# A change to a kernel

A Trainium2 kernel in raw Bass. Each change is traced through the code before it is run; then its result is given, and at the end why.

## The inputs

From the reference program:

~~~python
D_MODEL = 1024
BATCH = 1
SEQ = 256
DEPTH = 2
GRID_W = 64
CTX_LEN = 256
EPS = 1e-6
ROPE_THETA = 10000.0
Q_BLOCK = 128
D_MIX = D_MODEL
DA_HEADS = 4
DA_QK = 32
DA_V = 2 * DA_QK
DA_WIDTH = DA_HEADS * DA_V
DA_IN = 2 * DA_HEADS * 2 * DA_QK + DA_HEADS * DA_V
SSD_HEADS = 8
SSD_P = 64
SSD_INNER = SSD_HEADS * SSD_P
SSD_GROUPS = 2
SSD_STATE = 64
SSD_CONV = 3
SSD_CHUNK = 128
SSD_CONV_DIM = SSD_INNER + 2 * SSD_GROUPS * SSD_STATE
SSD_IN = SSD_INNER + SSD_CONV_DIM + 2 * SSD_HEADS
MLA_HEADS = 4
MLA_Q_RANK = 256
MLA_KV_RANK = 128
MLA_NOPE = 64
MLA_ROPE = 32
MLA_V = 64
MLA_WIDTH = MLA_HEADS * MLA_V
MLA_IN = MLA_Q_RANK + MLA_KV_RANK + MLA_ROPE
MLA_SCALE = (MLA_NOPE + MLA_ROPE) ** -0.5
IN_WIDTH = DA_IN + SSD_IN + MLA_IN
N_EXPERTS = 16
N_GROUPS = 4
TOP_K = 2
D_EXPERT = 512
kernel_name = 'hybrid_dit_diffattn_ssd_mla_moe'
~~~

The reference program's inputs, by name, type and shape:

~~~text
x: float32 [1, 256, 1024]
c: float32 [1, 1024]
ctx: float32 [1, 256, 1024]
c_ctx: float32 [1024]
norm_mix_g: float32 [2, 1024]
norm_ffn_g: float32 [2, 1024]
w_mod: float32 [2, 1024, 6144]
b_mod: float32 [2, 6144]
w_in: float32 [2, 1024, 2480]
w_out: float32 [2, 1024, 1024]
da_lambda: float32 [2, 4, 32]
da_subln_g: float32 [2, 64]
ssd_conv_w: float32 [2, 3, 768]
ssd_conv_b: float32 [2, 768]
ssd_dt_bias: float32 [2, 2, 8]
ssd_a_log: float32 [2, 2, 8]
ssd_d: float32 [2, 8]
ssd_norm_g: float32 [2, 512]
mla_q_norm_g: float32 [2, 256]
mla_kv_norm_g: float32 [2, 128]
mla_w_uq: float32 [2, 256, 384]
mla_w_ukv: float32 [2, 128, 512]
router_w: float32 [1024, 16]
router_bias: float32 [16]
exp_w_gate: float32 [2, 16, 1024, 512]
exp_w_up: float32 [2, 16, 1024, 512]
exp_w_down: float32 [2, 16, 512, 1024]
final_norm_g: float32 [1024]
~~~

## The kernel

This version passes the check below. Parts that the changes do not touch are left out, as marked.

~~~python
import math
from contextlib import ExitStack
import numpy as np
import concourse.bass as bass
from concourse import mybir
ALU = mybir.AluOpType
ACT = mybir.ActivationFunctionType
F32 = mybir.dt.float32
I32 = mybir.dt.int32
BF16 = mybir.dt.bfloat16
AX = mybir.AxisListType
P = 128
DM = 1024
KT = DM // P
NCTX, NLAT = 256, 256
T = NCTX + NLAT
TT = T // P
DEPTH = 2
GRID_W = 64
EPS = 1e-6
DA_H, DA_QK, DA_V = 4, 32, 64
SSD_H, SSD_P, SSD_N, SSD_INNER = 8, 64, 64, 512
# ... lines 23 to 35 left out
C_ID, C_MF, C_MB, C_ROT, C_COS, C_SIN, C_MROT, C_MCOS, C_MSIN, C_PE, C_PG, C_IOTA, C_TOK, NCONST = (
    0, 128, 256, 384, 512, 768, 1024, 1152, 1408, 1664, 1680, 1684, 1812, 1816)
RING = 4
SLOT = 4096
HALF = DM // 2
BLOCK = 64
X_BUFFERS = 4
HEAVY = [8, 4]
FIXED = 2
PAIRS = 3
ROWS = 6144
# ... lines 47 to 53 stand in the diff
    c = np.zeros((P, NCONST), np.float32)
    i = np.arange(P)
    c[:, C_ID:C_ID + P] = np.eye(P)
    c[:, C_MF:C_MF + P] = i[:, None] <= i[None, :]
    c[:, C_MB:C_MB + P] = i[:, None] >= i[None, :]
    half = DA_QK // 2
# ... lines 60 to 64 left out
    rows = NLAT // GRID_W
    row = np.repeat(np.arange(rows), GRID_W).astype(np.float32)
    col = np.tile(np.arange(GRID_W), rows).astype(np.float32)
# ... lines 68 to 115 left out
def z_after(layer, n):
    tiles = {1: 0, 3: 1, 5: 2} if layer == 0 else {1: 2, 3: 3}
    return tiles.get(n)
# ... lines 119 to 125 left out
def hybrid_dit_kernel(nc, consts, x, c, ctx, c_ctx, norm_mix_g, norm_ffn_g, w_mod, b_mod, w_in, w_out, da_lambda,
# ... lines 127 to 129 left out
    with ExitStack() as stack:
        def sb(name, *shape, dtype=F32):
            return stack.enter_context(nc.sbuf_tensor(name, list(shape), dtype))
        sems = {}
        def S(name, layer=None):
            key = name if layer is None else f"{name}_{layer}"
            if key not in sems:
                sems[key] = stack.enter_context(nc.semaphore(key))
            return sems[key]
        FIRST_T = [0, 2]
        cst = sb("cst", P, NCONST)
        ident = cst[:, C_ID:C_ID + P]
        tri = [cst[:, C_MF:C_MF + P], cst[:, C_MB:C_MB + P]]
        ones = sb("ones", P, P)
# ... lines 144 to 156 left out
        rstd = sb("rstd", P, T)
        small = sb("small", P, 64)
# ... lines 159 to 183 left out
        ew = take(2 * 1024).rearrange("p (d h i) -> p d h i", d=2, i=P)
        xdt = take(2 * 512).rearrange("p (d n) -> p d n", d=2)
        gm = take(512).rearrange("p (d g i) -> p d g i", d=2, i=P)
        y_acc = take(512)
        y_two = take(512)
        y_skip = take(512)
# ... lines 190 to 195 stand in the diff
        sc = take(64 * 12).rearrange("p (k n) -> p k n", n=64)
        assert at[0] <= 21760, at[0]
        probs = take(3072, tmp_at).rearrange("p (b m k) -> p b m k", b=3, m=2)
        probs_t = take(1024, tmp_at + 3072).rearrange("p (b k q) -> p b k q", b=2, q=P)
        stats = take(4 * 64, tmp_at + 4096).rearrange("p (s u m) -> p s u m", s=4, m=2)
        o_sb = take(512, tmp_at + 4352).rearrange("p (k n) -> p k n", n=256)
# ... lines 202 to 228 left out
        ps = stack.enter_context(nc.psum_tensor("ps", [P, 8, 512], F32))
# ... lines 230 to 236 left out
        after = [("in", 1, n, 0) for n in ("x", "bcv", "dtm", "qk", "z")] + [("out", 1, n, 0) for n in range(2)]
# ... lines 238 to 267 left out
        def turned_probs(n, nk):
            return ps[:, 6 if nk == NCTX else 6 + n % 2, :]
        def mod_in_attention(layer, s):
            return int(layer == 0 and 2 <= s < 2 + MODS_LEFT)
# ... lines 272 to 297 left out
        def _(pe):
# ... lines 299 to 302 left out
            def open_bank(name):
# ... lines 304 to 307 left out
                return ps[:, i % 2, :]
# ... lines 309 to 312 left out
            def tr(dst, src):
                n = src.shape[0]
                return nc.tensor.transpose(dst, src, ident[0:n, 0:n])
            def modulation(part):
                l, g, kk = part
                group = DEPTH_GROUPS * l + g
                bank = ps[:, MOD_BANK, :]
                if kk == 4:
                    pe.wait_ge(S("modrow_ready"), group + 1)
                    for s in range(4):
                        last = tr(bank[:, P * s:P * s + P], modrow[:, P * s:P * s + P])
# ... lines 324 to 336 left out
            def spare(n):
                for k in range(mod_done[0], min(mod_done[0] + n, len(MOD_PARTS))):
                    modulation(MOD_PARTS[k])
                mod_done[0] += n
# ... lines 341 to 360 left out
            def token_major(name, w, n, width, tiles):
                bank = open_bank(name)
                for i, t in enumerate(tiles):
# ... lines 364 to 395 left out
            def turn_steps(l):
                read_back(f"kr{l}")
                bank = open_bank(f"dt{l}")
                for t in range(TT):
                    last = tr(bank[:, 16 * t:16 * t + 16], rstd[0:16, P * t:P * t + P])
# ... lines 401 to 436 left out
            def rotate(l):
# ... lines 438 to 444 left out
                for hh in range(DA_H):
# ... lines 446 to 449 left out
                    spare(1)
# ... lines 451 to 455 left out
                spare(1)
            def scan_start(l):
                pe.wait_ge(S("xbc_ready"), 6 * l + 6)
                for t in range(TT):
                    bank = open_bank(f"xs{l}{t}")
                    for m in range(4):
                        last = tr(bank[:, P * m:P * m + P], xbc[:, m, P * t:P * t + P])
                    close_bank(last)
                bank = open_bank(f"btok{l}")
                for t in range(TT):
                    last = tr(bank[:, P * t:P * t + P], xbc[:, 4, P * t:P * t + P])
# ... lines 467 to 469 left out
                for d in range(2):
                    nc.tensor.matmul(bank[:, 32 * d:32 * d + 32], tri[d], sc[:, 2, 32 * d:32 * d + 32], start=True,
                                     stop=True)
                close_bank(nc.tensor.matmul(bank[:, 64:128], ones[:, :], sc[:, 2, :], start=True, stop=True))
# ... lines 474 to 484 left out
            def scan_tiles(l):
                tiles = range(FIRST_T[l], TT)
                def scores(i):
                    t = tiles[i]
                    for g in range(2):
                        bank = open_bank(f"cb{l}{t}{g}")
# ... lines 491 to 517 stand in the diff
                        pe.wait_ge(S("y_banks_read", l), i)
                    for d in range(2):
                        pe.wait_ge(S("xdt_ready"), 2 * tiles_before(l) + 2 * i + d + 1)
                        pe.wait_ge(S("w_ready", l), 2 * i + d + 1)
                        for hh in range(SSD_H):
                            last = nc.tensor.matmul(ps[:, 4, 64 * hh:64 * hh + 64], ews[i % 2][d][:, hh, :],
                                                    xdt_of(i, d)[:, 64 * hh:64 * hh + 64], start=(d == 0 and hh == 0),
                                                    stop=(d == 1 and hh == 7), skip_group_check=True)
                        for g in range(2):
                            r = slice(64 * g, 64 * g + 64)
# ... lines 528 to 538 stand in the diff
                before, groups_before = units0 * l, units0 // DA_H * l
                pe.wait_ge(S("roped"), l + 1)
                for s in range(len(units) - DA_H + LAG_TURN + 1):
                    if s == 1:
                        pe.wait_ge(S("y_banks_read", l), TT - FIRST_T[l])
                    if s == 2:
                        y_transposes(l, TT - 1, TT - FIRST_T[l])
                    if s == 3:
                        pe.wait_ge(evacuated, len(entry))
                    if s < len(units):
# ... lines 549 to 552 left out
                        if kind == "da":
                            r0 = 64 * (hh % 2)
                            for m in range(2):
                                r = slice(r0 + 32 * m, r0 + 32 * m + 32)
                                last = nc.tensor.matmul(ps[:, pair + m, 0:nk], qk[r, hh // 2, P * t:P * t + P],
                                                        qk[r, 2 + hh // 2, 0:nk], start=True, stop=True)
                        else:
                            last = nc.tensor.matmul(ps[:, pair, 0:nk], qm[0:HD, hh, P * t:P * t + P],
                                                    km[0:HD, hh, 0:nk], start=True, stop=True)
                        last.then_inc(S("scores_done"), 1)
                    spare(mod_in_attention(l, s))
                    n = s - 2
                    if 0 <= n < len(units):
# ... lines 566 to 576 left out
                        for k in range(nk // P):
                            last = tr(turned_probs(n, nk)[:, P * k:P * k + P], probs[:, n % 3, 0, P * k:P * k + P])
                        last.then_inc(S("probs_turned"), 1)
                    n = s - 3
                    if 0 <= n < len(units):
# ... lines 582 to 587 left out
                        for k in range(nk // P):
                            last = nc.tensor.matmul(ps[:, g % 2, 64 * hh:64 * hh + 64], probs_t[:, n % 2, k, :],
# ... lines 590 to 593 left out
                    if g is not None:
                        pe.wait_ge(S("o_ready"), groups_before + g + 1)
                        for m in range(2):
                            last = tr(ps[:, g % 2, 256 + P * m:256 + P * m + P],
# ... lines 598 to 612 left out
            def router(l):
# ... lines 614 to 622 left out
                for t in range(FIRST_T[l], TT):
                    last = tr(bank[:, NE * t:NE * t + NE], rstd[0:NE, P * t:P * t + P])
                close_bank(last)
            def to_rows(l):
                for t in range(FIRST_T[l], TT):
                    for half in range(2):
# ... lines 629 to 631 left out
                        for m in range(4):
                            last = tr(ps[:, 2 + half, P * m:P * m + P], u[:, 4 * half + m, P * t:P * t + P])
                        last.then_inc(S("ut_turned"), 1)
            def places(l):
                tiles = range(FIRST_T[l], TT)
# ... lines 637 to 639 left out
                for t in tiles:
# ... lines 641 to 645 left out
                for t in tiles:
# ... lines 647 to 649 left out
            def experts(l):
# ... lines 651 to 654 left out
                with pe.Fori(0, n_more + 1) as p:
                    def turn_x(b):
# ... lines 657 to 660 left out
                        for j in range(4):
                            last = tr(ps[:, 4, P * j:P * j + P], x_blk[:, b % X_BUFFERS, P * j:P * j + P])
# ... lines 663 to 778 left out
        def _(dve):
            step = Tally(S("vector_step"))
            read = Tally(evacuated)
            def link(ins):
                dve.wait_ge(step.sem, step.by(ins))
# ... lines 784 to 792 left out
            tt, ts, stt = v.tensor_tensor, v.tensor_scalar, v.scalar_tensor_tensor
            def modulation(part):
                l, g, kk = part
                group = DEPTH_GROUPS * l + g
                if kk == 3:
                    dve.wait_ge(S("mod_chunk_used"), 4 * group + 4)
                    v.tensor_copy(modrow[:, :], ps[:, MOD_BANK, :]).then_inc(S("modrow_ready"), 1)
# ... lines 800 to 802 left out
                tt(mod[:, l, 16 * g:16 * g + 16, :].rearrange("p (j s) c -> p j s c", s=4),
                   ps[:, MOD_BANK, :].rearrange("p (s j r) -> p j s r", s=4, j=4)[:, :, :, 0:2],
                   vec[:, l, 16 * g:16 * g + 16].rearrange("p (j s) -> p j s", s=4).unsqueeze(3)
                   .to_broadcast([P, 4, 4, 2]), ALU.add).then_inc(S("mod_placed"), 1)
# ... lines 807 to 813 left out
            def spare(n):
                for k in range(mod_done[0], min(mod_done[0] + n, len(MOD_PARTS))):
                    modulation(MOD_PARTS[k])
                mod_done[0] += n
# ... lines 818 to 828 left out
            def norm(name, c0):
# ... lines 830 to 834 left out
                for k in range(KT):
                    if name == "0mix" and k == 2:
                        spare(1)
                    tt(u[:, k, c0:T], h[:, k, c0:T], rstd[:, c0:T], ALU.mult).then_inc(S("u_scaled"), 1)
            def project(l):
# ... lines 840 to 855 left out
                v.tensor_copy(rstd[0:16, :], bank[0:16, :])
                emptied(v.tensor_copy(km[NOPE:HD, 0, :], bank[NOPE:HD, :]))
            def take_steps(l):
# ... lines 859 to 861 left out
                emptied(tt(sc[:, 0, :].rearrange("p (d t h) -> p d t h", d=2, t=TT), bank,
                           bcast[:, l, B_DTB:B_DTB + 16].rearrange("p (d h) -> p d h", d=2).unsqueeze(2)
                           .to_broadcast([P, 2, TT, SSD_H]), ALU.add))
# ... lines 865 to 869 left out
            def latents_mean(l):
                c0 = P * FIRST_T[l]
                bank = claim(f"cqms{l}")
                emptied(ts(r_lat[:, 0, c0:T], bank[:, 0:T - c0], DM / QR, EPS, ALU.mult, ALU.add))
                bank = claim(f"ckvms{l}")
                emptied(ts(r_lat[:, 1, :], bank, DM / KVR, EPS, ALU.mult, ALU.add))
# ... lines 876 to 892 left out
            def rope(dst, bank, cos, sin, r):
                emptied(tt(rope_tmp[r, :], bank[r, 0:NLAT], sin[r, :], ALU.mult))
                link(tt(dst, dst, cos[r, :], ALU.mult))
                own_read()
                link(tt(dst, dst, rope_tmp[r, :], ALU.add))
            def rotate(l):
# ... lines 899 to 903 left out
                for hh in range(DA_H):
                    rope(qm[0:HD, hh, NCTX:T], claim(f"qmrot{l}{hh}"), cst[:, C_MCOS:C_MCOS + NLAT],
                         cst[:, C_MSIN:C_MSIN + NLAT], slice(0, HD))
                    spare(1)
                rope(km[NOPE:HD, 0, NCTX:T], claim(f"krrot{l}"), cos, sin, slice(NOPE, HD))
                spare(1)
                v.tensor_copy(km[NOPE:HD, 1:4, :], km[NOPE:HD, 0:1, :].to_broadcast([ROPE, 3, T])).then_inc(
                    S("roped"), 1)
            def steps_start(l):
                stt(sc[:, 1, :], sc[:, 0, :], -1.0, sc[:, 0, :], ALU.mult, ALU.max).then_inc(S("dt_abs"), 1)
            def steps_one(l):
                dve.wait_ge(S("dt_exp"), 2 * l + 1)
                ts(sc[:, 3, :], sc[:, 2, :], 1.0, None, ALU.add).then_inc(S("dt_u"), 1)
            def steps_end(l):
                dve.wait_ge(S("dt_u"), l + 1)
                link(ts(sc[:, 4, :], sc[:, 3, :], 1.0, None, ALU.is_equal))
                link(stt(sc[:, 5, :], sc[:, 3, :], -1.0, sc[:, 4, :], ALU.add, ALU.add))
                link(v.reciprocal(sc[:, 5, :], sc[:, 5, :]))
                dve.wait_ge(S("dt_exp"), 2 * l + 2)
                link(tt(sc[:, 5, :], sc[:, 5, :], sc[:, 6, :], ALU.mult))
                link(tt(sc[:, 5, :], sc[:, 5, :], sc[:, 4, :], ALU.add))
                link(tt(sc[:, 5, :], sc[:, 5, :], sc[:, 2, :], ALU.mult))
                link(stt(sc[:, 1, :], sc[:, 0, :], 0.0, sc[:, 5, :], ALU.max, ALU.add))
                link(stt(sc[:, 2, 0:32].rearrange("p (t h) -> p t h", t=TT),
                         sc[:, 1, 0:32].rearrange("p (t h) -> p t h", t=TT), -1.0,
                         sc[:, 7, 0:8].unsqueeze(1).to_broadcast([P, TT, SSD_H]), ALU.mult, ALU.mult))
                stt(sc[:, 2, 32:64].rearrange("p (t h) -> p t h", t=TT),
                    sc[:, 1, 32:64].rearrange("p (t h) -> p t h", t=TT), -1.0,
                    sc[:, 7, 8:16].unsqueeze(1).to_broadcast([P, TT, SSD_H]), ALU.mult,
                    ALU.mult).then_inc(S("da_ready"), 1)
            def scan_start(l):
# ... lines 935 to 939 left out
                emptied(v.tensor_copy(sc[:, 8:10, :], bank[:, 0:128].rearrange("p (a n) -> p a n", n=64)))
                own_read()
                tt(sc[:, 10, :], sc[:, 9, :], sc[:, 8, :], ALU.subtract).then_inc(S("cum_ready"), 1)
            def scan_states(l):
                dve.wait_ge(S("decays_ready"), l + 1)
                tt(sc[:, 5, :], sc[:, 5, :], sc[:, 1, :], ALU.mult).then_inc(S("to_end_ready"), 1)
# ... lines 946 to 949 left out
                for n, (d, t, nxt) in enumerate(state_steps(l)):
                    bank = claim(f"state{l}{n}")
                    for g in range(2):
                        r = slice(64 * g, 64 * g + 64)
                        dec = sc[r, 4, 32 * d + 8 * t + 4 * g:32 * d + 8 * t + 4 * g + 4]
                        last = tt(state[r, d, nxt, :].rearrange("p (h n) -> p h n", n=64),
                                  state[r, d, t, :].rearrange("p (h n) -> p h n", n=64),
                                  dec.unsqueeze(2).to_broadcast([64, 4, 64]), ALU.mult)
# ... lines 958 to 963 left out
            def scan_tiles(l):
                tiles = range(FIRST_T[l], TT)
                def masked_scores(i):
                    if i >= 2:
                        dve.wait_ge(S("w_ready", l), 2 * (i - 1))
                    for g in range(2):
                        bank = claim(f"cb{l}{tiles[i]}{g}")
                        for d in range(2):
                            last = tt(gms[i % 2][:, d, g, :], bank[:, 0:P], tri[d], ALU.mult)
                        emptied(last)
                def clamp(i, d):
                    dve.wait_ge(S("rows_cast", l), 2 * i + d + 1)
                    for hh in range(SSD_H):
                        last = ts(ews[i % 2][d][:, hh, :], ps[:, 2 + hh // 4, P * (hh % 4):P * (hh % 4) + P],
                                  sc[:, 8, 32 * d + 8 * tiles[i] + hh:32 * d + 8 * tiles[i] + hh + 1], 0.0,
                                  ALU.subtract, ALU.min)
                    last.then_inc(S("decay_clamped", l), 1)
# ... lines 981 to 1019 stand in the diff
                    last = ts(u[:, 2 + m, P * t:P * t + P], bank[:, P * m:P * m + P],
                              vec[:, l, V_SSDG + m:V_SSDG + m + 1], None, ALU.mult)
                emptied(last)
            def lam(l):
                lv = bcast[:, l, B_LAM:B_LAM + 128].rearrange("p (a b n) -> p a b n", a=2, b=2)
                link(tt(o_sq[:, 0:64].rearrange("p (a n) -> p a n", a=2), lv[:, :, 0, :], lv[:, :, 1, :], ALU.mult))
                v.tensor_reduce(small[:, 4:6], o_sq[:, 0:64].rearrange("p (a n) -> p a n", a=2), AX.X,
                                ALU.add).then_inc(S("lam_sums"), 1)
                dve.wait_ge(S("lam_exp"), l + 1)
                link(tt(small[:, 8:9], small[:, 7:8], small[:, 6:7], ALU.subtract))
                link(ts(small[:, 8:9], small[:, 8:9], lam_init(l), None, ALU.subtract))
            def attention(l):
# ... lines 1032 to 1034 left out
                for s in range(len(units) - DA_H + LAG_PLACE + 1):
                    if s == 2:
                        y_turned(l, TT - 1)
                    if s < len(units):
# ... lines 1039 to 1042 left out
                        link(v.tensor_reduce(mx[:, s, 0:nm], ps[:, pair:pair + nm, 0:nk], AX.X, ALU.max))
                        ts(nb[:, s, 0:nm], mx[:, s, 0:nm], -(DA_SCALE if kind == "da" else MLA_SCALE), None,
                           ALU.mult).then_inc(S("max_ready"), 1)
                    n = s - 1
                    if 0 <= n < len(units):
                        kind, t, hh, nk = units[n]
                        dve.wait_ge(S("exp_done"), units0 * l + n + 1)
                        if kind == "da":
                            link(v.reciprocal(rr[:, n, :], rs[:, n, :]))
                            link(tt(rr[:, n, 1:2], rr[:, n, 1:2], small[:, 8:9], ALU.mult))
                            link(ts(probs[:, n % 3, 1, 0:nk], probs[:, n % 3, 1, 0:nk], rr[:, n, 1:2], None, ALU.mult))
# ... lines 1054 to 1057 left out
                    spare(mod_in_attention(l, s))
                    for lag, part in ((LAG_OUT, take_out), (LAG_NORM, norm_out), (LAG_PLACE, place_out)):
                        g = head_part(s, lag)
                        if g is not None and DA_H * g < len(units):
                            part(l, g)
            def take_out(l, g):
                kind = attention_units(l)[DA_H * g][0]
                dve.wait_ge(S("heads_done"), units0 * l + DA_H * (g + 1))
                bank = ps[:, g % 2, 0:256].rearrange("p (h n) -> p h n", n=DA_V)
                ob = o_sb[:, int(kind == "ml"), :].rearrange("p (h n) -> p h n", n=DA_V)
                if kind == "ml":
                    tt(ob, bank, stats[:, 3, DA_H * g:DA_H * g + 4, 0:1].to_broadcast([P, DA_H, DA_V]),
                       ALU.mult).then_inc(S("o_ready"), 1)
                else:
# ... lines 1072 to 1074 left out
                    v.tensor_reduce(small[:, 12:16], sq, AX.X, ALU.add).then_inc(S("o_squared"), 1)
            def norm_out(l, g):
                kind, t, _, _ = attention_units(l)[DA_H * g]
                if kind == "da":
                    ob = o_sb[:, 0, :].rearrange("p (h n) -> p h n", n=DA_V)
                    dve.wait_ge(S("o_rstd"), units0 // 8 * l + t - FIRST_T[l] + 1)
                    tt(ob, ob, small[:, 12:16].unsqueeze(2).to_broadcast([P, DA_H, DA_V]),
                       ALU.mult).then_inc(S("o_ready"), 1)
            def place_out(l, g):
                kind, t, _, _ = attention_units(l)[DA_H * g]
                dve.wait_ge(S("o_turned"), units0 // DA_H * l + g + 1)
                bank = ps[:, g % 2, 256:512].rearrange("p (m n) -> p m n", n=P)
                if kind == "da":
                    ts(u[:, 0:2, P * t:P * t + P], bank, vec[:, l, V_SUBG:V_SUBG + 1], 1.0 - lam_init(l), ALU.mult,
# ... lines 1089 to 1103 left out
            def add_experts(l, norm_name):
                tiles = range(FIRST_T[l], TT)
                def add_squares(i):
                    dve.wait_ge(S("squares"), squares_base[norm_name] + i + 1)
                    cols = slice(P * tiles[i], P * tiles[i] + P)
                    ins = v.tensor_reduce(rstd[:, cols], u[:, :, cols].rearrange("p k t -> p t k"), AX.X, ALU.add)
                    if i == len(tiles) - 1:
                        ins.then_inc(S("squares_summed"), 1)
                def combine(i):
                    t = tiles[i]
# ... lines 1114 to 1118 left out
                for i, t in enumerate(tiles):
                    if i + 1 < len(tiles):
# ... lines 1121 to 1131 left out
                add_squares(len(tiles) - 1)
            def router(l):
# ... lines 1134 to 1138 left out
                v.tensor_copy(tri_bf, tri[0])
                v.tensor_copy(ones_bf, ones[:, :])
                emptied(v.tensor_copy(rstd[0:NE, P * f:T], claim(f"logits_t{l}")[0:NE, 0:T - P * f]))
# ... lines 1142 to 1144 left out
                link(ts(aff, aff, 1.0, None, ALU.add))
                link(v.reciprocal(aff, aff))
                link(tt(sel, aff, bcast[:, l, B_RB:B_RB + NE].unsqueeze(1).to_broadcast([P, n, NE]), ALU.add))
# ... lines 1148 to 1197 left out
                ts(slot_ids[:, f:TT, :], slot_sum[:, f:TT, :], -1.0, None, ALU.add).then_inc(S("slots_ready"), 1)
# ... lines 1199 to 1211 left out
                v.tensor_copy(passes[:, l:l + 1], small[:, 25:26]).then_inc(S("passes_ready"), 1)
# ... lines 1213 to 1216 left out
            def experts(l):
# ... lines 1218 to 1223 left out
                with dve.Fori(0, n_more + 1) as p:
# ... lines 1225 to 1229 left out
                    def take_y(b):
                        dve.wait_ge(S("down_done", l), p * nb + (nb + b + 1))
                        dve.wait_ge(S(f"y_stored{b % 2}", l), p * (16 * nb) + 32 * (b // 2 + 1))
                        v.tensor_copy(y_sb[:, b % 2, :], ps[:, 6 + b % 2, :]).then_inc(S("y_ready", l), 1)
# ... lines 1234 to 1239 left out
            v.memset(ones[:, :], 1.0).then_inc(S("ones_ready"), 1)
            v.memset(ones_mean[:, :], 1.0 / DM).then_inc(S("ones_ready"), 1)
            v.memset(small[:, 20:21], EPS)
# ... lines 1243 to 1245 left out
            link(ts(small[:, 32:48], small[:, 32:48], 1.0, None, ALU.add))
            link(v.reciprocal(small[:, 32:48], small[:, 32:48]))
            emptied(tt(cond[:, :, 0:2].rearrange("p k c -> p c k"), bank,
                       small[:, 32:48].rearrange("p (c k) -> p c k", c=2), ALU.mult))
# ... lines 1250 to 1293 left out
        def _(act):
            a = nc.scalar.activation
            step = Tally(S("scalar_step"))
            def link(ins):
                act.wait_ge(step.sem, step.by(ins))
# ... lines 1299 to 1302 left out
            def rsqrt(dst, src, sem, scale=1.0, bias=0.0):
                link(a(dst, src, ACT.Ln, scale=scale, bias=bias))
                a(dst, dst, ACT.Exp, scale=-0.5).then_inc(sem, 1)
            def norm(name, c0, source, gains, shifts):
                if name in ("1mix", "final"):
                    for t in range(TT if name == "1mix" else NLAT // P):
# ... lines 1309 to 1311 left out
                        a(u[:, :, cols], h[:, :, cols], ACT.Square).then_inc(S("squares"), 1)
                for k in range(KT if name not in ("1mix", "final") else 0):
                    wait_evac("h31" if source is None else f"{source}{k}")
                    a(squares_of(name)[:, k, c0:T], h[:, k, c0:T], ACT.Square).then_inc(S("squares"), 1)
                wait_evac(f"ms{name}")
                rsqrt(rstd[:, c0:T], rstd[:, c0:T], S("rstd_ready"))
# ... lines 1318 to 1329 left out
            def project(l):
                for m in range(6):
                    act.wait_ge(filled, entry[f"xbc{l}{m}"] + 1)
                    c0 = first_column(l, "xbc", m)
                    a(xbc[:, m, c0:T], ps[:, entry[f"xbc{l}{m}"] % 2, 0:T - c0], ACT.Identity,
# ... lines 1335 to 1341 left out
                for m in range(3):
                    wait_evac(f"lat{l}{m}")
                    c0 = first_column(l, "lat", m)
                    a(latent_sq[:, m, c0:T], latent[:, m, c0:T], ACT.Square).then_inc(S("latent_sq"), 1)
# ... lines 1346 to 1351 left out
            def steps(l):
                act.wait_ge(S("dt_abs"), l + 1)
                a(sc[:, 2, :], sc[:, 1, :], ACT.Exp, scale=-1.0).then_inc(S("dt_exp"), 1)
                link(a(sc[:, 7, 0:16], bcast[:, l, B_ALOG:B_ALOG + 16], ACT.Exp))
                act.wait_ge(S("dt_u"), l + 1)
                a(sc[:, 6, :], sc[:, 3, :], ACT.Ln).then_inc(S("dt_exp"), 1)
            def scan(l):
                act.wait_ge(S("cum_ready"), l + 1)
                a(sc[:, 3, :], sc[:, 8, :], ACT.Exp)
                a(sc[:, 4, :], sc[:, 9, :], ACT.Exp)
                a(sc[:, 5, :], sc[:, 10, :], ACT.Exp).then_inc(S("decays_ready"), 1)
# ... lines 1363 to 1379 stand in the diff
                act.wait_ge(S("lam_sums"), l + 1)
                a(small[:, 6:8], small[:, 4:6], ACT.Exp).then_inc(S("lam_exp"), 1)
                for s in range(len(units) - DA_H + LAG_OUT + 1):
                    if s < len(units):
                        kind, t, hh, nk = units[s]
                        nm = 2 if kind == "da" else 1
# ... lines 1386 to 1388 left out
                        for m in range(nm):
                            last = a(probs[:, s % 3, m, 0:nk], ps[:, 2 + 2 * (s % 2) + m, 0:nk], ACT.Exp,
                                     scale=DA_SCALE if kind == "da" else MLA_SCALE, bias=nb[:, s, m:m + 1],
                                     accum_out=rs[:, s, m:m + 1])
# ... lines 1393 to 1403 left out
                    if g is not None and units[DA_H * g][0] == "da":
                        t = units[DA_H * g][1]
                        act.wait_ge(S("o_squared"), units0 // 8 * l + t - FIRST_T[l] + 1)
                        rsqrt(small[:, 12:16], small[:, 12:16], S("o_rstd"), 1.0 / DA_V, small[:, 20:21])
            def experts(l):
# ... lines 1409 to 1411 left out
                a(aff, lg, ACT.Exp, scale=-1.0).then_inc(S("logits_exp"), 1)
                for t in range(f, TT):
                    for half in range(2):
                        act.wait_ge(S("ut_turned"), ut_count(l, t, half) + 1)
                        nc.scalar.copy(u_tok[:, t, :].rearrange("p (k q) -> p k q", q=P)[:, :, 64 * half:64 * half + 64],
                                       ps[:, 2 + half, :].rearrange("p (q k) -> p k q", k=KT)).then_inc(
# ... lines 1418 to 1425 left out
                with act.Fori(0, n_more + 1) as p:
# ... lines 1427 to 1435 left out
                    def copy_x(b):
                        act.wait_ge(S("x_turned", l), p * nb + (X_BUFFERS + b + 1))
                        act.wait_ge(S("gu_done", l), p * nb + (nb + b - 1))
                        nc.scalar.copy(x_t[:, b % 2, :, :], ps[:, 4, :].rearrange("p (j s) -> p j s", s=P)).then_inc(
                            S("x_t_ready", l), 1)
                    def silu(b):
                        act.wait_ge(S("gu_done", l), p * nb + (nb + b + 1))
                        a(silu_g, ps[:, 2 + b % 2, 0:256], ACT.Silu).then_inc(S("silu_done", l), 1)
                    def copy_hidden(b):
                        act.wait_ge(S("hid_turned", l), p * nb + (b + 1))
                        nc.scalar.copy(hid_t, ps[:, 5, 0:256].rearrange("p (j s) -> p j s", s=P)).then_inc(
# ... lines 1447 to 1483 left out
            for dst, src in vec_loads[:4]:
                act.dma_start(dst, src).then_inc(S("const_landed"), 16)
            act.wait_ge(filled, entry["conds"] + 1)
            a(small[:, 32:48], ps[:, entry["conds"] % 2, 0:2 * KT], ACT.Exp, scale=-1.0).then_inc(S("cond_exp"), 1)
            for dst, src in vec_loads[4:]:
                act.dma_start(dst, src).then_inc(S("const_landed"), 16)
# ... lines 1490 to 1506 left out
        def _(pool):
            g = nc.gpsimd
            def hb(ap):
                return ap.unsqueeze(2).to_broadcast([P, SSD_H, SSD_P])
            def xs(t):
                return xbc[:, 0:4, P * t:P * t + P].rearrange("p m (a n) -> p m a n", a=2)
            def xb(ap):
                return ap.rearrange("p (m a) -> p m a", a=2).unsqueeze(3).to_broadcast([P, 4, 2, SSD_P])
            def experts(l):
# ... lines 1516 to 1524 left out
                for t in range(FIRST_T[l], TT):
                    for k, dst in enumerate((y_tok, y_tok2)):
                        g.indirect_dma_start(dst[:, t, :], None, slots,
                                             bass.IndirectOffsetOnAxis(ap=slot_ids[:, t, k:k + 1], axis=0),
                                             bounds_check=ROWS - 1, oob_is_err=False).then_inc(S(f"y_back{t}", l), 16)
            for dst, src in bcast_loads:
                g.dma_start(dst, src).then_inc(S("bcast_landed"), 16)
# ... lines 1532 to 1534 left out
            for l in range(DEPTH):
                first = FIRST_T[l]
                pool.wait_ge(S("to_end_ready"), l + 1)
                for n, (d, t, _) in enumerate(state_steps(l)):
                    if n >= 2:
                        pool.wait_ge(filled, entry[f"state{l}{n - 2}"] + 1)
                    g.tensor_tensor(xdt[:, n % 2, :].rearrange("p (m a n) -> p m a n", m=4, a=2), xs(t),
# ... lines 1542 to 1553 stand in the diff
                                    xb(sc[:, 1, at_dt:at_dt + 8]), ALU.mult).then_inc(S("xdt_ready"), 1)
# ... lines 1555 to 1587 stand in the diff
            held = {}
            def chunk_source(key):
                kind, l, n, k = key
                if kind == "mod":
                    return [(2 * 2048, w_mod[l].rearrange("(k p) n -> p k n", p=P)[:, 2 * k:2 * k + 2,
                                                                                 2048 * n:2048 * n + 2048], 0, 2048)]
# ... lines 1594 to 1600 left out
            def load(i, key):
# ... lines 1602 to 1604 left out
                for total, src, a, row in chunk_source(key):
                    dst = ring[:, i % RING, 0:total].rearrange("p (k n) -> p k n", n=row)[:, :, a:a + src.shape[2]]
                    sp.dma_start(dst, src).then_inc(landed_sem(i), 16)
# ... lines 1608 to 1652 left out
            for dst, src in cond_loads:
                sp.dma_start(dst, src).then_inc(S("cond_landed"), 16)
# ... lines 1655 to 1660 left out
            for k in range(ZERO_DMAS):
                n = ROWS * DM // (P * ZERO_DMAS * 256)
                sp.dma_start(slots.rearrange("(z p r) n -> z p (r n)", z=ZERO_DMAS, p=P)[k].rearrange(
                    "p (r n) -> p r n", n=256), zeros[:, :].unsqueeze(1).to_broadcast([P, n, 256])).then_inc(
# ... lines 1665 to 1693 left out
~~~

## The check

Each version is built for the chip and then run in the instruction-level simulator with its race detector on. The run must end, and the outputs must be finite and agree with the reference within bounds. A version can fail by a data race, a semaphore race, a deadlock, NaN or inf, wrong values, a read of memory that it has not written, or a refusal by the build. The simulator fills memory that was never written with NaN and refuses most reads of bytes that still belong to an earlier tile.

## Change 1, to the kernel above

~~~diff
--- before.py
+++ after.py
@@ -47,7 +47,8 @@
 ZERO_DMAS = 4
 MOD_BANK = 7
 DEPTH_GROUPS = 3
-MODS_LEFT = 12
+SCAN_MODS = (1, 1, 1)
+MODS_LEFT = 13
 MOD_PARTS = [(l, g, kk) for l in range(DEPTH) for g in range(DEPTH_GROUPS) for kk in range(5)]
 LAG_OUT, LAG_NORM, LAG_TURN, LAG_PLACE = 7, 8, 9, 10
 def shape_constants():
@@ -190,6 +191,7 @@
         ews = [[ew[:, d] for d in range(2)],
                [u[:, k:k + 2, :].rearrange("p k t -> p (k t)").rearrange("p (h i) -> p h i", i=P) for k in (0, 6)]]
         gms = [gm, rt[:, 0:8, :, :].rearrange("p s t e -> p (s t e)").rearrange("p (d g i) -> p d g i", d=2, i=P)]
+        y_sums = [y_acc, rstd[:, :]]
         b_tok_row = b_tok.rearrange("p t n -> p (t n)")
         def xdt_of(i, d):
             return b_tok_row if d == 0 and i % 2 else xdt[:, d, :]
@@ -491,27 +493,23 @@
                         r = slice(64 * g, 64 * g + 64)
                         close_bank(nc.tensor.matmul(bank[:, 0:P], xbc[r, 4, P * t:P * t + P],
                                                     xbc[r, 5, P * t:P * t + P], start=True, stop=True))
-                def cast_rows(i):
-                    for d in range(2):
-                        n = 2 * i + d
-                        pe.wait_ge(S("rows_built", l), n + 1)
-                        if n >= 1:
-                            pe.wait_ge(S("decay_clamped", l), n)
-                        for b in range(2):
-                            last = nc.tensor.matmul(ps[:, 2 + b, :], ones[:, :],
-                                                    ews[i % 2][d][:, 4 * b:4 * b + 4, :].rearrange("p h i -> p (h i)"),
-                                                    start=True, stop=True)
-                        last.then_inc(S("rows_cast", l), 1)
-                        spare(1)
+                def cast_rows(i, d):
+                    n = 2 * i + d
+                    pe.wait_ge(S("rows_built", l), n + 1)
+                    if n >= 1:
+                        pe.wait_ge(S("decay_clamped", l), n)
+                    for b in range(2):
+                        last = nc.tensor.matmul(ps[:, 2 + b, :], ones[:, :],
+                                                ews[i % 2][d][:, 4 * b:4 * b + 4, :].rearrange("p h i -> p (h i)"),
+                                                start=True, stop=True)
+                    last.then_inc(S("rows_cast", l), 1)
                 scores(0)
-                cast_rows(0)
+                for d in range(2):
+                    cast_rows(0, d)
+                    spare(SCAN_MODS[0])
+                scores(1)
+                cast_rows(1, 0)
                 for i, t in enumerate(tiles):
-                    if i + 1 < len(tiles):
-                        cast_rows(i + 1)
-                    if i:
-                        y_transposes(l, t - 1, i)
-                    if i + 1 < len(tiles):
-                        scores(i + 1)
                     if i == 0:
                         pe.wait_ge(S("states_done"), l + 1)
                     else:
@@ -528,11 +526,20 @@
                             last = nc.tensor.matmul(ps[:, 5 + g, 256 * d:256 * d + 256], xbc[r, 5, P * t:P * t + P],
                                                     state[r, d, t, :], start=True, stop=True)
                     last.then_inc(S("y_summed", l), 1)
+                    if i + 1 < len(tiles):
+                        cast_rows(i + 1, 1)
+                        spare(SCAN_MODS[1])
+                    if i + 2 < len(tiles):
+                        scores(i + 2)
+                        cast_rows(i + 2, 0)
+                        spare(SCAN_MODS[2])
+                    if i:
+                        y_transposes(l, t - 1, i)
             def y_transposes(l, t, count):
                 pe.wait_ge(S("y_normed", l), count)
                 bank = open_bank(f"yT{l}{t}")
                 for m in range(4):
-                    last = tr(bank[:, P * m:P * m + P], y_acc[:, P * m:P * m + P])
+                    last = tr(bank[:, P * m:P * m + P], y_sums[(t - FIRST_T[l]) % 2][:, P * m:P * m + P])
                 close_bank(last)
             def attention(l):
                 units = attention_units(l)
@@ -981,39 +988,43 @@
                 masked_scores(0)
                 for d in range(2):
                     clamp(0, d)
-                    spare(1)
+                    spare(SCAN_MODS[0])
+                masked_scores(1)
+                clamp(1, 0)
                 for i, t in enumerate(tiles):
-                    for d in range(2):
-                        if i + 1 < len(tiles):
-                            clamp(i + 1, d)
-                        if i and d == 0:
-                            y_norm(l, t - 1)
-                        if i + 1 < len(tiles):
-                            spare(1)
                     if i:
-                        y_turned(l, t - 1)
+                        y_norm(l, t - 1)
                     if i + 1 < len(tiles):
-                        masked_scores(i + 1)
+                        clamp(i + 1, 1)
                     dve.wait_ge(S("y_summed", l), i + 1)
-                    for d, dst in ((1, y_two), (0, y_acc)):
+                    y_sum = y_sums[i % 2]
+                    for d, dst in ((1, y_two), (0, y_sum)):
                         last = tt(dst.rearrange("p (g h n) -> p g h n", g=2, h=4),
                                   ps[:, 5:7, 256 * d:256 * d + 256].rearrange("p g (h n) -> p g h n", h=4),
                                   sc[:, 3, 32 * d + 8 * t:32 * d + 8 * t + 8].rearrange("p (g h) -> p g h", g=2)
                                   .unsqueeze(3).to_broadcast([P, 2, 4, SSD_P]), ALU.mult)
                     link(last)
-                    link(tt(y_acc, y_acc, y_two, ALU.add))
-                    tt(y_acc, y_acc, ps[:, 4, :], ALU.add).then_inc(S("y_banks_read", l), 1)
+                    link(tt(y_sum, y_sum, y_two, ALU.add))
+                    tt(y_sum, y_sum, ps[:, 4, :], ALU.add).then_inc(S("y_banks_read", l), 1)
                     dve.wait_ge(S("y_banks_read", l), i + 1)
                     dve.wait_ge(S("skip_ready"), tiles_before(l) + i + 1)
-                    link(tt(y_acc, y_acc, y_skip, ALU.add))
+                    link(tt(y_sum, y_sum, y_skip, ALU.add))
                     dve.wait_ge(S("z_ready"), l + 1)
-                    tt(y_acc, y_acc, z[:, t, :], ALU.mult).then_inc(S("y_gated", l), 1)
+                    tt(y_sum, y_sum, z[:, t, :], ALU.mult).then_inc(S("y_gated", l), 1)
+                    if i + 1 < len(tiles):
+                        spare(SCAN_MODS[1])
+                    if i + 2 < len(tiles):
+                        masked_scores(i + 2)
+                        clamp(i + 2, 0)
+                        spare(SCAN_MODS[2])
+                    if i:
+                        y_turned(l, t - 1)
                 y_norm(l, TT - 1)
             def y_norm(l, t):
                 i = t - FIRST_T[l]
                 dve.wait_ge(S("y_gated", l), i + 1)
                 dve.wait_ge(S("y_squared", l), i + 1)
-                ts(y_acc, y_acc, small[:, 0:1], None, ALU.mult).then_inc(S("y_normed", l), 1)
+                ts(y_sums[i % 2], y_sums[i % 2], small[:, 0:1], None, ALU.mult).then_inc(S("y_normed", l), 1)
             def y_turned(l, t):
                 bank = claim(f"yT{l}{t}")
                 for m in range(4):
@@ -1363,17 +1374,21 @@
                 wait_evac(f"z{l}{TT - 1}")
                 a(z[:, FIRST_T[l]:TT, :], z[:, FIRST_T[l]:TT, :], ACT.Silu).then_inc(S("z_ready"), 1)
                 exp_and_ln()
-                def decays(i):
-                    for d in range(2):
-                        act.wait_ge(S("decay_clamped", l), 2 * i + d + 1)
-                        a(ews[i % 2][d], ews[i % 2][d], ACT.Exp).then_inc(S("decay_exp", l), 1)
-                decays(0)
-                for i in range(TT - FIRST_T[l]):
-                    if i + 1 < TT - FIRST_T[l]:
-                        decays(i + 1)
+                n = TT - FIRST_T[l]
+                def decays(i, d):
+                    act.wait_ge(S("decay_clamped", l), 2 * i + d + 1)
+                    a(ews[i % 2][d], ews[i % 2][d], ACT.Exp).then_inc(S("decay_exp", l), 1)
+                decays(0, 0)
+                decays(0, 1)
+                decays(1, 0)
+                for i in range(n):
+                    if i + 1 < n:
+                        decays(i + 1, 1)
                     act.wait_ge(S("y_gated", l), i + 1)
-                    link(a(y_two, y_acc, ACT.Square, accum_out=small[:, 1:2]))
+                    link(a(y_two, y_sums[i % 2], ACT.Square, accum_out=small[:, 1:2]))
                     rsqrt(small[:, 0:1], small[:, 1:2], S("y_squared", l), 1.0 / SSD_INNER, small[:, 20:21])
+                    if i + 2 < n:
+                        decays(i + 2, 0)
             def attention(l):
                 units = attention_units(l)
                 mx, nb, rs, rr = (stats[:, s] for s in range(4))
@@ -1542,12 +1557,11 @@
                                     xb(sc[:, 5, 32 * d + 8 * t:32 * d + 8 * t + 8]), ALU.mult).then_inc(
                         S("xde_ready", l), 1)
                 tiles = range(first, TT)
-                def rows(i):
-                    for d in range(2):
-                        at_dt = 32 * d + 8 * tiles[i]
-                        g.tensor_tensor(ews[i % 2][d], tri[d].unsqueeze(1).to_broadcast([P, SSD_H, P]),
-                                        sc[:, 2, at_dt:at_dt + 8].unsqueeze(2).to_broadcast([P, SSD_H, P]),
-                                        ALU.mult).then_inc(S("rows_built", l), 1)
+                def rows(i, d):
+                    at_dt = 32 * d + 8 * tiles[i]
+                    g.tensor_tensor(ews[i % 2][d], tri[d].unsqueeze(1).to_broadcast([P, SSD_H, P]),
+                                    sc[:, 2, at_dt:at_dt + 8].unsqueeze(2).to_broadcast([P, SSD_H, P]),
+                                    ALU.mult).then_inc(S("rows_built", l), 1)
                 def x_dt(i, d):
                     at_dt = 32 * d + 8 * tiles[i]
                     g.tensor_tensor(xdt_of(i, d).rearrange("p (m a n) -> p m a n", m=4, a=2), xs(tiles[i]),
@@ -1555,33 +1569,40 @@
                 def skip(i):
                     g.tensor_tensor(y_skip.rearrange("p (m a n) -> p m a n", m=4, a=2), xs(tiles[i]),
                                     xb(bcast[:, l, B_D:B_D + 8]), ALU.mult).then_inc(S("skip_ready"), 1)
-                def weights(i):
+                def weights(i, d):
                     pool.wait_ge(evacuated, entry[f"cb{l}{tiles[i]}1"] + 1)
-                    for d in range(2):
-                        pool.wait_ge(S("decay_exp", l), 2 * i + d + 1)
-                        for gg in range(2):
-                            part = ews[i % 2][d][:, 4 * gg:4 * gg + 4, :]
-                            last = g.tensor_tensor(part, part, gms[i % 2][:, d, gg, :].unsqueeze(1).to_broadcast(
-                                [P, 4, P]), ALU.mult)
-                        last.then_inc(S("w_ready", l), 1)
-                rows(0)
+                    pool.wait_ge(S("decay_exp", l), 2 * i + d + 1)
+                    for gg in range(2):
+                        part = ews[i % 2][d][:, 4 * gg:4 * gg + 4, :]
+                        last = g.tensor_tensor(part, part, gms[i % 2][:, d, gg, :].unsqueeze(1).to_broadcast(
+                            [P, 4, P]), ALU.mult)
+                    last.then_inc(S("w_ready", l), 1)
+                rows(0, 0)
+                rows(0, 1)
                 pool.wait_ge(filled, entry[f"state{l}{len(state_steps(l)) - 1}"] + 1)
                 x_dt(0, 0)
                 x_dt(0, 1)
                 skip(0)
                 pool.wait_ge(filled, max(entry[f"z{l}{t}"] for t in tiles) + 1)
-                rows(1)
-                weights(0)
+                rows(1, 0)
+                rows(1, 1)
+                weights(0, 0)
+                weights(0, 1)
                 x_dt(1, 0)
-                for i in range(1, len(tiles)):
-                    weights(i)
-                    pool.wait_ge(S("y_summed", l), i)
-                    x_dt(i, 1)
-                    if i + 1 < len(tiles):
-                        rows(i + 1)
-                        x_dt(i + 1, 0)
-                    pool.wait_ge(S("y_gated", l), i)
-                    skip(i)
+                weights(1, 0)
+                for i in range(len(tiles) - 1):
+                    pool.wait_ge(S("y_summed", l), i + 1)
+                    x_dt(i + 1, 1)
+                    if i + 2 < len(tiles):
+                        rows(i + 2, 0)
+                        rows(i + 2, 1)
+                    weights(i + 1, 1)
+                    if i + 2 < len(tiles):
+                        x_dt(i + 2, 0)
+                    pool.wait_ge(S("y_gated", l), i + 1)
+                    skip(i + 1)
+                    if i + 2 < len(tiles):
+                        weights(i + 2, 0)
                 experts(l)
         @block.sync
         def _(sp):
~~~

### Trace

1. The diff, in order.
- Constants: `SCAN_MODS = (1, 1, 1)`; `MODS_LEFT` goes from 12 to 13.
- Buffers: `y_sums = [y_acc, rstd[:, :]]`, both [128, 512] F32 in SBUF.
- PE: `cast_rows(i, d)` is split by direction; `scores` runs up to two tiles ahead. Banks 0/1 (`cb`, `yT`), 2/3 (rows), 4-6 (sums) and 7 (modulation) are involved. `y_transposes` reads the alternating sum.
- DVE: `masked_scores`, `clamp`, `y_norm`, `y_turned` and `spare` are reordered; the sum lands in `y_sums[i % 2]`.
- ACT: `decays(i, d)` is split; Square reads `y_sums[i % 2]`.
- Pool: `rows` and `weights` are split and reordered around `y_summed` and `y_gated`.

2. Modulation count. The old scan spent 2 per tile on layer 0, so 8, plus 12 left. The new PE count is 2 before the loop, 3 at `SCAN_MODS[1]` (i=0,1,2) and 2 at `SCAN_MODS[2]` (i=0,1), so 7; 7+13=20=8+12. DVE gives 2+3+2 at the same conditions. `mod_in_attention` now covers s=2..14. Does bank 7 meet `turned_probs`? At s=14 the turned unit is n=12. Layer 0 has two context tiles with four heads of each kind. The unit order is in left-out lines: the boundary to `nk=512` would be 16 if both kinds come first, and 8 otherwise, where the old s=13 (n=11) would already share the bank. The step from 11 to 12 crosses neither boundary.

3. Does the bank order still match `entry`? The attention code has `pe.wait_ge(evacuated, len(entry))` at s=3 of each layer. A table already holding both layers would stop layer 0 there, so `entry` grows as PE opens banks. PE now opens cb0, cb1, cb2 (i=0), cb3 and yT0 (i=1), yT1, yT2, with yT3 in attention; each cb has two banks. DVE claims masked 0, 1, 2 (i=0), masked 3 then `y_turned` 0 (i=1), turned 1, 2, 3. The sequences agree. Layer 1: cb2, cb3, yT2, yT3 on both.

4. Start-up waits. PE `cast_rows(1, 0)` has n=2: `rows_built` 3 and `decay_clamped` 2. Pool builds rows 0,0; 0,1; 1,0; 1,1 without waiting for a y sum. DVE clamps (0,0), (0,1), then masked(1), then (1,0) on `rows_cast` 3. ACT takes exp 1, 2, 3. Pool's `weights(0,*)` need exp 1 and 2; `weights(1, 0)` needs cb1 evacuated and exp 3. All are supplied.

5. Trip i=0. PE needs `w_ready` 2 and `xdt_ready` 2, both met, and raises `y_summed` to 1. `cast_rows(1, 1)` needs `rows_built` 4 and `decay_clamped` 3. DVE's `clamp(1, 1)` waits for `rows_cast` 4 before it waits for `y_summed` 1; PE reaches that cast after the sums and needs no later DVE step. Pool passes `y_summed` 1, runs `x_dt(1,1)`, `rows(2,*)`, then `weights(1,1)` on `decay_exp` 4, which ACT gives before waiting for `y_gated` 1. DVE gates, then masked(2) waits for `w_ready` 2. PE's `cast_rows(2,0)` needs `rows_built` 5 and clamped 4, both available. Then `clamp(2,0)`, exp 5, `weights(2,0)`. No cycle.

6. Middle trip i=1. DVE begins with `y_norm` of tile 0: `y_squared` 1 follows `y_gated` 1. PE needs `w_ready` 4, `xdt_ready` 4 and `y_banks_read` 1. `clamp(2,1)` gets `rows_cast` 6 after `y_summed` 2. masked(3) waits for `w_ready` 4, already needed by the sums. PE does `cast_rows(3,0)` (n=6, clamped 6) before yT0, so DVE's `clamp(3,0)` ahead of `y_turned` is served. yT0's bank reuse waits for a cb3 bank, emptied by masked(3), which needs no yT0.

7. Last trips. i=2: `cast_rows(3,1)` waits for clamped 7; `weights(3,1)` makes `w_ready` 8. i=3: only sums, yT2 and `y_norm(l, TT-1)`. In layer 1, n=2: Pool's loop runs once with x_dt(1,1), weights(1,1), skip(1); ACT's `decays(1,0)` is valid since tile 1 exists.

8. Could a spare close a cycle? Suppose PE at kk=4 waits for `modrow_ready` from DVE's kk=3. DVE reaches that spare with earlier PE work only: at i=0 its gate needs `y_summed` 1, issued ahead of PE's `spare(SCAN_MODS[1])`. The casts feeding the DVE clamps also precede the later PE spare. Part k on PE needs at most DVE part k-1.

9. Reuse of `ews`, `xdt`, `gms`. Pool's `rows(i+2,*)` overwrites tile i's weights after `y_summed` i+1, whose increment is on the last matmul; per the Trainium skill's TensorE page, matmuls complete in program order. `x_dt(i+2, 0)` and `x_dt(i+1, 1)` stand behind the same wait, including the `b_tok_row` copy for odd tiles. gms[0] is rewritten by masked(2) after `w_ready` 2, gms[1] by masked(3) after 4. `skip(i+1)` waits for `y_gated` i+1, after the old skip value is read.

10. Is `rstd` free? Rows 0:16 hold dt until PE's `turn_steps`; DVE claims that bank in `take_steps`, so the transposes are complete before the tile 1 write. The norm's `u_scaled` readers are earlier DVE instructions, which DVE's `link` waits before the tile 1 write cover. The next printed writer is the following norm, through a mean bank behind the output projection; `y_transposes(l, TT - 1, ...)` at s=2 precedes it on PE. All 512 columns are written by the d=0 product before the add reads them, and `link(last)` separates the two.

11. Sum alternation. Tile 2 writes `y_acc` again; yT0's PE read is closed by `bank = claim(f"yT{l}{t}")` in `y_turned` at the end of i=1. Tile 3 on `rstd` follows `y_turned` of tile 1 at the end of i=2. `y_two` is written by ACT Square and rewritten by DVE at the next tile, after `y_norm` waited for `y_squared` i. `small[:, 0:1]` is read by that `y_norm` before the later gate that lets ACT rewrite it.

12. PSUM. Banks 2/3: each cast waits for `decay_clamped` n, so DVE has finished reading. Banks 4-6: `y_banks_read` i. Attention at s=0 takes banks 2/3 after `w_ready` 8, which implies the last clamp; s=1 waits for `y_banks_read`. The skill's PSUM page forbids two engines in one bank and quadrant together; these waits keep them apart.

13. Legality: the new operands are F32 SBUF slices of the old shape; Pool touches no PSUM; no space is added.

14. Weighing: no fault was found. The riskiest new access is `rstd` as second sum; it is closed by the dt claim before it, and by `y_turned` and the s=2 transposes after it. What remains is left-out code that might use `rstd` during the scan, or fix a bank order. The forecast is a pass.

Verdict before the run: it passes the check (chance of passing: 87 in 100).

### Result

The version passed the check. It also gave the right result on a Trainium2 chip.

## Why change 1 passed

A near version deadlocked:

~~~text
DeadlockException: Deadlock detected!
simulate(): machine quiescent with 41 timeline(s) still parked — deadlock:
  core 0 I-1047: parked on SemWait { wait: SyncWait { sync_type: semaphore, id: 133, ant_name: Some("mod_placed"), wait_mode: sem_ge_imm, wait_value: Some(6), wait_reg: None }, receive_overhead_ns: 29 }
  core 0 I-4940: parked on SemWait { wait: SyncWait { sync_type: semaphore, id: 144, ant_name: Some("scores_done"), wait_mode: sem_ge_imm, wait_value: Some(20), wait_reg: None }, receive_overhead_ns: 7 }
[cut]
~~~

From that version to this one:

~~~diff
--- before.py
+++ after.py
@@ -49,5 +49,5 @@
 DEPTH_GROUPS = 3
 SCAN_MODS = (1, 1, 1)
-MODS_LEFT = 12
+MODS_LEFT = 13
 MOD_PARTS = [(l, g, kk) for l in range(DEPTH) for g in range(DEPTH_GROUPS) for kk in range(5)]
 LAG_OUT, LAG_NORM, LAG_TURN, LAG_PLACE = 7, 8, 9, 10
~~~

The easiest place to break was the tally of modulation parts. The old scan on layer 0 ran `spare(1)` eight times on DVE: two before the loop and two in each of three trips. The new one runs seven: two at `SCAN_MODS[0]`, three at `SCAN_MODS[1]`, two at `SCAN_MODS[2]`. `MODS_LEFT = 13` restores 7 + 13 = 20, the old 8 + 12, through `int(layer == 0 and 2 <= s < 2 + MODS_LEFT)`.

With 12, layer 0 reaches 19 and the last part of `MOD_PARTS` is left over. That part is the sixth group's kk = 4, whose DVE half increments `mod_placed`, so the semaphore stays at 5 while I-1047 is parked on 6. I-4940, parked on `scores_done` 20, fits a PE that stopped after unit 18's scores, at s=18. There the turned unit is n=16, likely the first with `nk` of 512, from which on `turned_probs` alternates between bank 6 (even n, so n=16) and bank 7 (odd n). Bank 7 is also `MOD_BANK`. Which engine issued I-1047 is likely PE; its line is left out.

The rule comes from the code and the message: all 30 parts must be issued before the wait for the sixth `mod_placed`. The reordered waits and the second sum in `rstd` passed the simulator and gave the right result on the chip.

The trace in hindsight. The forecast was right. Step 2 decided it: it recounted 7 + 13 = 20 = 8 + 12, the very count that the near version misses by one. It treated the window only as a question of sharing bank 7 and did not ask what waits for the last part. Its unit boundary rested on left-out lines; the parked `scores_done` 20 fits 16.

Step 7 is false in "i=3: only sums, yT2": on that trip DVE also runs `y_norm(l, t - 1)` for tile 2 before the sums. The order still closes, since `y_squared` 3 follows `y_gated` 3.

Step 3's bank order and step 10's free `rstd` rested partly on left-out lines. The pass and the right result on the chip support both.

To carry over. When a reordering changes how often a shared filler such as `spare` is called, recount its calls on every engine and check that the total still reaches the last part before the wait on that part's semaphore.
